# A change to a kernel

A Trainium2 kernel in raw Bass. Each change is traced through the code before it is run; then its result is given, and at the end why.

## The inputs

From the reference program:

~~~python
D_MODEL = 1024
BATCH = 1
SEQ = 256
DEPTH = 2
DEC_BATCH = 8
DEC_SEQ = 4
PAST_LEN = 1024
PAGE_SIZE = 128
N_EVEN = (DEPTH + 1) // 2
N_ODD = DEPTH // 2
D_FF = 2816
EPS = 1e-6
H_A = 8
DH_A = 64
H_IDX = 16
D_IDX = 64
TOPK_MAX = 256
IDX_Q_BLOCK = 64
H_B = 8
DH_B = 64
R_DECAY = 64
R_AAA = 64
R_GATE = 128
D_B_IN = 3 * H_B * DH_B + R_DECAY + R_AAA + R_GATE
LNX_EPS = 64e-5
H_C = 4
DK_C = 64
DV_C = 128
ROPE_BASE = 10000.0
H_D = 4
DK_D = 64
DV_D = 128
CONV_W = 4
CHUNK = 64
D_AB_IN = 3 * H_A * DH_A + H_IDX * D_IDX + D_IDX + H_IDX + D_B_IN
D_AB_OUT = H_A * DH_A + H_B * DH_B
D_CD_IN = 2 * H_C * DK_C + 2 * H_C * DV_C + 2 * H_D * DK_D + 2 * H_D * DV_D + 2 * H_D
D_CD_OUT = H_C * DV_C + H_D * DV_D
kernel_name = 'hybrid_dsa_rwkv7_retnet_mlstm_step'
F32 = jnp.float32
~~~

The reference program's inputs, by name, type and shape:

~~~text
x_prompt: float32 [1, 256, 1024]
x_sample: float32 [8, 4, 1024]
cache_k: float32 [1, 80, 128, 8, 64]
cache_v: float32 [1, 80, 128, 8, 64]
cache_kidx: float32 [1, 80, 128, 64]
state_rwkv: float32 [1, 8, 8, 64, 64]
state_shift: float32 [1, 8, 1792]
state_ret: float32 [1, 8, 4, 64, 128]
state_mlstm_C: float32 [1, 8, 4, 128, 64]
state_mlstm_n: float32 [1, 8, 4, 64]
state_mlstm_m: float32 [1, 8, 4]
state_conv: float32 [1, 8, 3, 512]
page_table: int32 [8, 8]
norm_g: float32 [2, 6, 1024]
ffn_wg: float32 [2, 2, 1024, 2816]
ffn_wu: float32 [2, 2, 1024, 2816]
ffn_wd: float32 [2, 2, 2816, 1024]
ab_w_in: float32 [1, 1024, 4432]
ab_w_out: float32 [1, 1024, 1024]
kidx_g: float32 [1, 64]
rwkv_mu: float32 [1, 1792]
rwkv_w0: float32 [1, 512]
rwkv_w2: float32 [1, 64, 512]
rwkv_a0: float32 [1, 512]
rwkv_a2: float32 [1, 64, 512]
rwkv_g2: float32 [1, 128, 512]
rwkv_kk: float32 [1, 512]
rwkv_ka: float32 [1, 512]
rwkv_rk: float32 [1, 8, 64]
rwkv_lnx_g: float32 [1, 512]
rwkv_lnx_b: float32 [1, 512]
cd_w_in: float32 [1, 1024, 3080]
cd_w_out: float32 [1, 1024, 1024]
ret_gn: float32 [1, 4, 128]
conv_w: float32 [1, 4, 512]
conv_b: float32 [1, 512]
mlstm_if_b: float32 [1, 2, 4]
mlstm_gn: float32 [1, 4, 128]
~~~

## The kernel

This version passes the check below. Parts that the changes do not touch are left out, as marked.

~~~python
from contextlib import ExitStack
import numpy as np
import concourse.bass as bass
from concourse import mybir
F32 = mybir.dt.float32
I32 = mybir.dt.int32
ALU = mybir.AluOpType
ACT = mybir.ActivationFunctionType
AX_X = mybir.AxisListType.X
P = 128
D_MODEL, D_FF = 1024, 2816
KT = D_MODEL // P
FT = D_FF // P
TP = 256
NB, TS = 8, 4
NS = NB * TS
NT = TP + NS
# ... lines 18 to 24 left out
class Chip:
    def __init__(self, nc, ctx, ins, outs):
# ... lines 27 to 35 left out
        sb, sem = self.sb, self.sem
# ... lines 37 to 45 left out
        self.ident = sb("ident", [P, P])
# ... lines 47 to 65 left out
        self.gate_scaled, self.up_scaled, self.silu_done, self.hidden_done = (
            sem(n) for n in ("gate_scaled", "up_scaled", "silu_done", "hidden_done"))
# ... lines 68 to 81 left out
    def sb(self, name, shape, dt=F32, ctx=None):
        return self.place(name, shape, dt, ctx)[0]
# ... lines 84 to 99 left out
    def store(self, eng, out, src):
        self.stores += 1
        eng.dma_start(out, src).then_inc(self.stored, 16)
# ... lines 103 to 130 left out
def act_mask(act, hi, a):
    return act.activation(hi, a, ACT.Copy)
# ... lines 133 to 185 left out
class Pre:
# ... lines 187 to 192 left out
    def act_high(self, act, n):
        c = self.c
        act.activation(c.xhi[:, n], c.x[:, n], ACT.Copy, scale=c.gains[:, self.gain, n:n + 1]).then_inc(c.xhi_made, 1)
    def act_square(self, act, n0, n1):
        act.activation(self.sq[:, n0:n1], self.c.x[:, n0:n1], ACT.Square).then_inc(self.c.x_sq, n1 - n0)
    def act_sd(self, act, bank):
        c = self.c
        act.wait_ge(c.pre_sum, self.nth + 1)
        act.activation(self.sd[:, :], bank[:, 0:NT], ACT.Sqrt, scale=1.0 / D_MODEL,
                       bias=c.eps[:, 0:1]).then_inc(c.pre_sd, 1)
# ... lines 203 to 224 left out
class Tail:
# ... lines 226 to 245 left out
    def act(self, act, bank):
# ... lines 247 to 249 left out
        act.activation(self.sd[:, :], bank[:, 0:NT], ACT.Sqrt, scale=f2 / D_MODEL,
                       bias=c.eps[:, 0:1] if f2 == 1 else c.eps[:, 1:2]).then_inc(c.post_sd, 1)
# ... lines 252 to 305 left out
def start_stage(c, gain, prefetch):
    loaded, gains_loaded = c.stage_sem("const_loaded"), c.stage_sem("gains_loaded")
# ... lines 308 to 317 left out
    def scalar(act):
        for t, n in ((c.ones, "ones"), (c.eps, "eps"), (c.ident, "ident"), (c.half_ones, "half_ones")):
            act.dma_start(t[:], c.ins[n]).then_inc(loaded, 16)
# ... lines 321 to 326 left out
        act.wait_ge(loaded, 64)
    def tensor(pe):
        pe.wait_ge(loaded, 64)
    def vector(dve):
# ... lines 331 to 336 left out
        dve.wait_ge(loaded, 64)
# ... lines 338 to 340 left out
def ffn_stage(c, f, pre, next_gain, prefetch):
    gain = 6 * (f // 2) + (1 if f % 2 == 0 else 5)
    gu, dn = c.ins["w_gu"][f], c.ins["w_down"][f]
    gate_scaled, up_scaled, silu_done, hidden_done = c.gate_scaled, c.up_scaled, c.silu_done, c.hidden_done
# ... lines 345 to 350 left out
        def sb(n, shape, dt=F32):
            return c.sb(f"{n}{f}", shape, dt, ctx=ctx)
# ... lines 353 to 409 left out
    def scalar(act):
        pre.act_sd(act, c.banks[6])
        with act.Fori(0, FT // 2) as i:
            for b in range(2):
                act.wait_ge(gate_scaled, i * 2 + (pairs0 + b + 1))
                act.activation(silu[:, b], gate[:, b], ACT.Silu).then_inc(silu_done, 1)
        tail.warm(act)
        for n in range(KT):
# ... lines 418 to 421 left out
            act.activation(yg[:, n], c.banks[4 + n % 2][:, 0:NT], ACT.Copy, scale=c.gains[:, gain, n:n + 1]).then_inc(y_done, 1)
        tail.act(act, c.banks[6])
    def vector(dve):
        def scale(u, i=0):
# ... lines 426 to 445 left out
        scale(0)
        scale(1)
# ... lines 448 to 450 left out
        for u in range(2, RING):
            scale(u)
            split_pair(c, dve, first, u + AHEAD)
            mask_hidden(u)
        with dve.Fori(1, loops) as i:
            for u in range(RING):
                scale(u, i)
                split_pair(c, dve, first, u + AHEAD, i)
                mask_hidden(u, i)
        for u in range(loops * RING, FT):
            scale(u)
# ... lines 462 to 472 left out
    def gpsimd(pool):
        with pool.Fori(0, FT // 2) as i:
            for b in range(2):
# ... lines 476 to 478 left out
                pool.wait_ge(silu_done, n)
# ... lines 480 to 493 left out
    def one(u, i=0):
# ... lines 495 to 546 left out
        mm = pe.matmul(c.banks[7][0:n, i:i + 1], c.rstd[0:1, t0:t0 + n], c.ones[0:1, 0:1], start=True, stop=True)
    mm.then_inc(rt_sum, 1)
def ab_in_stage(c, z, vtok, idx, pre):
# ... lines 550 to 556 left out
    def sync(sp):
        send_pair_loop(c, sp, stream, RING, 3)
        send_pairs(c, sp, stream, 16, 2)
        for dst, src in ((idx.kidg[:, :], "kidg"), (idx.cmask[:, :, :], "cmask"), (idx.nmask[:, :], "nmask"), (idx.nmask32[:, :], "nmask32"),
                         (idx.esel[:, :], "esel"), (idx.wmask[:, :, :], "wmask"), (idx.bsel[:, :, :], "bsel")):
            sp.dma_start(dst, c.ins[src]).then_inc(idx.par_loaded, 16)
# ... lines 563 to 573 left out
    def scalar(act):
# ... lines 575 to 584 left out
        for i, (t0, n) in enumerate(TOK):
            act.activation(rt[0:n, i:i + 1], c.banks[7][0:n, i:i + 1], ACT.Copy).then_inc(rt_ready, 1)
        for i, (t0, n) in enumerate(TOK):
# ... lines 588 to 592 left out
            act.activation(vtok[0:n, i], c.banks[4 + i][0:n, :], ACT.Copy, scale=rt[0:n, i:i + 1]).then_inc(v_done, 1)
# ... lines 594 to 603 left out
def rwkv_stage(c, z, vtok, ymix):
    nc = c.nc
    c.limit = nc.sbuf_top
    S = {}
# ... lines 608 to 612 left out
        S[n] = c.stage_sem(n + "_rk")
    with ExitStack() as ctx:
        def sb(n, shape):
            return c.sb(n + "_rk", shape, ctx=ctx)
# ... lines 617 to 634 left out
        spare = c.ring[:, :].rearrange("p s a k m -> p (s a k m)")
        AR = spare[:, 0:2 * HP * NP_].rearrange("p (a h n) -> p a h n", a=2, h=HP)
        BK = spare[:, 2 * HP * NP_:4 * HP * NP_].rearrange("p (h c a l) -> p h c a l", h=HP, c=CH, a=2)
        BKt = spare[:, 4 * HP * NP_:4 * HP * NP_ + CH * HP * P].rearrange("p (c h n) -> p c h n", c=CH, h=HP)
        G = c.down[:, :].rearrange("p s k m -> p (s k m)")[:, 0:CH * 2 * HP * P].rearrange("p (c q h n) -> p c q h n", c=CH, q=2, h=HP)
        av, Gt = c.xscratch2[:, 0:HP], c.xscratch2[:, HP:2 * HP]
        spare = z[:, 0:16].rearrange("p a t -> p (a t)")
        PW = [spare[:, o:o + CH * HP * L].rearrange("p (m l) -> p m l", l=L) for o in (0, CH * HP * L)]
        PWT = [spare[:, 2 * CH * HP * L:3 * CH * HP * L].rearrange("p (m l) -> p m l", l=L),
# ... lines 644 to 652 left out
        B = c.banks
# ... lines 654 to 662 left out
        def _(sp):
            for dst, src in ((par[:, 0:14 + 7 * HP], "rk_par"), (shiftT[:, :, :], "shiftT")):
                sp.dma_start(dst, c.ins[src]).then_inc(S["mix_loaded"], 16)
            for dst, src in ((wa2[:, :], "wa2"), (g2[:, :], "g2"), (seg[:, :], "seg"), (gmask[:, :, :], "gmask"), (amask[:, :, :], "amask"), (bmask[:, :], "bmask"),
                             (id2[:, :], "id2"), (pair_cols[:, :, :], "pair_cols"), (pair_rows[:, :, :], "pair_rows")):
                sp.dma_start(dst, c.ins[src]).then_inc(S["par_loaded"], 16)
# ... lines 669 to 682 left out
        def _(dve):
            def ln(ins):
                c.link(dve, "dve", ins)
# ... lines 686 to 825 left out
            dve.tensor_tensor(ymix[:, 4:8], e3, Gt[:, :, :], ALU.mult).then_inc(S["yn_done"], 1)
        @block.scalar
        def _(act):
# ... lines 829 to 832 left out
            for h in range(HP):
                act.wait_ge(S["lora_sum"], h + 1)
                act.activation(e1[:, h], B[h][:, 0:NT], ACT.Sigmoid, bias=w0[:, h:h + 1]).then_inc(S["lora_out"], 1)
            for h in range(HP):
                act.wait_ge(S["lora_sum"], HP + h + 1)
                act.activation(av[:, h], B[4 + h][:, 0:NT], ACT.Sigmoid, bias=a0[:, h:h + 1]).then_inc(S["lora_out"], 1)
            for h in range(HP):
                act.wait_ge(S["lora_sum"], 2 * HP + h + 1)
                act.activation(Gt[:, h], B[h][:, 0:NT], ACT.Copy).then_inc(S["lora_out"], 1)
# ... lines 842 to 849 left out
            act.activation(e2, e2, ACT.Exp, scale=-1.0).then_inc(S["w_done"], 1)
            act.wait_ge(S["zeroed"], 3)
            for c_ in range(CH):
                act.wait_ge(S["act_grp"], c_ + 1)
                n = L if c_ < 4 else NS
                for q in range(2):
                    lo = (1 - q) * 64
                    last = act.activation(U[lo:lo + n, c_, q], B[c_ % 3][lo:lo + n, 0:256].rearrange("p (h l) -> p h l", h=HP), ACT.Copy)
                last.then_inc(S["act_out"], 1)
            for c_ in range(CH):
                act.wait_ge(S["act_grp"], CH + c_ + 1)
                act.activation(BKt[:, c_], B[(CH + c_) % 3][:, :].rearrange("p (h l) -> p h l", h=HP), ACT.Copy).then_inc(S["act_out"], 1)
            n = 0
            for it in range(1, 6):
                src, dst = (it - 1) % 2, it % 2
                for g, (m0, m1) in enumerate(GROUPS[it > 1]):
# ... lines 866 to 868 left out
                    act.activation(PW[dst][:, m0:m1], B[g][:, 0:w].rearrange("p (m n) -> p m n", n=L), ACT.Copy).then_inc(S["pw_out"], 1)
                    if it < 5:
                        act.wait_ge(S["pwt_sum"], n)
                        act.activation(PWT[dst][:, m0:m1], B[3 + g][:, 0:w].rearrange("p (m n) -> p m n", n=L), ACT.Copy).then_inc(S["pwt_out"], 1)
            act.wait_ge(S["i0_sum"], 1)
            act.activation(I0[:, :, :, :], B[5][:, 0:256].rearrange("p (h a t) -> p h a t", h=HP, a=2), ACT.Copy).then_inc(S["i0_out"], 1)
            for c_ in range(CH):
                act.wait_ge(S["sa_sum"], c_ + 1)
                for q in range(2):
                    last = act.activation(U[half(q), c_, q], B[1][half(q), 0:256].rearrange("p (h l) -> p h l", h=HP), ACT.Copy)
# ... lines 879 to 881 left out
                act.activation(yT[:, :, c_ * L:c_ * L + n], B[2][:, 0:HP * n].rearrange("p (h t) -> p h t", h=HP), ACT.Copy).then_inc(S["y_out"], 1)
# ... lines 883 to 886 left out
            act.activation(rows8, B[4][0:8, 0:NT], ACT.Sqrt, scale=1.0 / 64, bias=c.eps[0:8, 3:4]).then_inc(S["var_sd"], 1)
        @block.tensor
        def _(pe):
# ... lines 890 to 908 left out
            for c_ in range(CH):
# ... lines 910 to 912 left out
                for q in range(2):
                    lo = (1 - q) * 64
                    for h in range(HP):
                        mm = pe.matmul(B[c_ % 3][lo:lo + n, h * L:h * L + L], v[:, h, c_ * L:c_ * L + n],
                                       c.ident[:, half(q)], start=True, stop=True)
                mm.then_inc(S["act_grp"], 1)
            pe.wait_ge(S["bk_done"], 1)
            for c_ in range(CH):
                pe.wait_ge(S["act_out"], CH + c_ - 2)
                for h in range(HP):
                    mm = pe.transpose(B[(CH + c_) % 3][:, h * P:h * P + P], BK[:, h, c_].rearrange("p a l -> p (a l)"), c.ident[:, :])
# ... lines 924 to 955 left out
            for it in range(1, 6):
                src, dst = (it - 1) % 2, it % 2
# ... lines 958 to 962 left out
                for g, (m0, m1) in enumerate(groups):
# ... lines 964 to 967 left out
                    for m in range(m0, m1):
                        for q in range(2):
                            mm = pe.matmul(B[g][half(q), (m - m0) * L:(m - m0) * L + L], PWT[src][half(q), m], PW[src][half(q), m], start=True, stop=True)
                    mm.then_inc(S["pw_sum"], 1)
                    if it < 5:
                        for m in range(m0, m1):
                            for q in range(2):
                                mm = pe.matmul(B[3 + g][half(q), (m - m0) * L:(m - m0) * L + L], PW[src][half(q), m], PWT[src][half(q), m], start=True, stop=True)
                        mm.then_inc(S["pwt_sum"], 1)
                n = n0
                for g, (m0, m1) in enumerate(groups):
# ... lines 979 to 984 left out
                    for m in range(m0, m1):
                        for q in range(2):
                            mm = pe.matmul(B[6 + n % 2][half(q), (m - m0) * L:(m - m0) * L + L], PW[dst][half(q), m], X[half(q), m], start=True, stop=True)
# ... lines 988 to 1001 left out
            for c_ in range(CH):
# ... lines 1003 to 1008 left out
                if c_ == 4:
                    pe.wait_ge(S["i0_out"], 1)
                    for h in range(HP):
                        for q in range(2):
                            mm = pe.matmul(B[0][q * 64:q * 64 + NS, h * L:h * L + L], I0[half(q), h, 0], c.ident[half(q), half(q)], start=True, stop=True)
# ... lines 1014 to 1033 left out
                for h, q in heads:
                    if 0 < c_ < 4:
                        mm = pe.matmul(B[2][half(q), h * n:h * n + n], ST[half(q), (c_ - 1) % 2, h], AR[half(q), 1, h, c_ * L:c_ * L + L], start=False, stop=True, skip_group_check=True)
                    if c_ == 4:
                        mm = pe.matmul(B[2][half(q), h * n:h * n + n], c.ident[half(q), half(q)], I0[half(q), h, 1], start=False, stop=True, skip_group_check=True)
# ... lines 1039 to 1085 left out
def dsa_stage(c, z, vtok, ymix, idx):
    nc = c.nc
    c.limit = nc.sbuf_top
    S = {n: c.stage_sem(n + "_ds") for n in (
        "ki_sq", "ki_sum", "ki_sd", "ki_done", "wi_sum", "wi_done", "qi_done", "qz_zero", "qz_done",
        "ip_sum", "ip_rel", "ip_acc", "is_sum", "is_rel", "is_used", "is_out",
        "tp_max", "tp_rep", "mp_done", "q_moved", "ts_max", "ts_rep", "ms_done",
        "sp_sum", "ri_done", "nb_done", "sp_exp", "pn_done", "pt_sum", "pt_out", "op_sum", "op_out",
        "ks_sum", "ks_out", "mb_sum", "mb_done", "ss_nb", "ss_exp", "ss_norm", "st_sum", "st_out", "pv_sum", "pv_out", "kv_used")}
    kv_landed = [c.stage_sem(f"kv_landed{i}") for i in range(6)]
    S["par_loaded"] = idx.par_loaded
    with ExitStack() as ctx:
        def sb(n, shape, dt=F32):
            return c.sb(n + "_ds", shape, dt, ctx=ctx)
# ... lines 1100 to 1104 left out
        spare = c.down[:, :].rearrange("p s k m -> p (s k m)")
        rel4 = spare[:, 0:4 * 512].rearrange("p (u n) -> p u n", u=4)
        rel = rel4[:, 0:3]
        sc = spare[:, 3 * 512:3 * 512 + 2 * KEYS].rearrange("p (g n) -> p g n", g=2)
        kisq, kisd = (spare[:, 3 * 512 + i * NT:3 * 512 + (i + 1) * NT] for i in range(2))
        ip, work = ymix[:, 4:6, 0:TP], z[:, 10:12, 0:TP]
# ... lines 1111 to 1113 left out
        above = ymix[0:NS, 4:8].rearrange("p a t -> p (a t)")[:, 0:KEYS]
# ... lines 1115 to 1137 left out
        def page_of(slot, j):
# ... lines 1139 to 1142 left out
            return two_pages[:, (j - 6) * 512:(j - 5) * 512] if j >= 6 else spare[:, PIECES[j]:PIECES[j] + 512]
        block = ctx.enter_context(nc.Block())
        B = c.banks
# ... lines 1146 to 1151 left out
        def _(sp):
            def load(src, b, slot, js=range(NPG)):
                for j in js:
                    sp.dma_start(page_of(slot, j),
                                 c.ins[src][bass.ds(idx.numbers[b][j], 1)].rearrange("a p n -> (a p) n")).then_inc(kv_landed[slot], 16)
            def load_halves(src, b, slots_of, used):
                for u in range(2):
                    sp.wait_ge(S["kv_used"], used - 1 + u)
                    for e in range(2):
                        load(src, b + e, slots_of[b + e], range(4 * u, 4 * u + 4))
# ... lines 1162 to 1194 left out
        def _(pe):
# ... lines 1196 to 1198 left out
            for t in range(2):
                pe.matmul(B[1][:, t * 16:t * 16 + 16], z[0:16, 31, t * P:t * P + P], c.ident[0:16, 0:16], start=True, stop=True)
# ... lines 1201 to 1244 left out
            def probs_out(h):
# ... lines 1246 to 1248 left out
                for kt in range(2):
                    for t in range(2):
                        mm = pe.transpose(B[2 + h % 2][:, kt * TP + t * P:kt * TP + t * P + P], pa[:, h % 2, t, kt * P:kt * P + P], c.ident[:, :])
# ... lines 1252 to 1279 left out
            for h in range(8):
# ... lines 1281 to 1287 left out
                for t in range(2):
                    mm = pe.matmul(out[t], c.ident[:, :], mp[:, t], start=False, stop=True, skip_group_check=True)
# ... lines 1290 to 1308 left out
            def weights_transposed(g):
                pe.wait_ge(S["ss_norm"], g + 1)
                for m in range(3):
# ... lines 1312 to 1314 left out
                    for j in range(4 * m, min(4 * m + 4, 9)):
                        w = P if j < 8 else NS
                        mm = pe.transpose(B[m][0:w, (j - 4 * m) * P:(j - 4 * m + 1) * P], sc[:, g, j * P:j * P + w], c.ident[:, :])
                    mm.then_inc(S["st_sum"], 1)
            def heads_transposed(g):
                pe.wait_ge(S["pv_out"], g + 1)
                pe.wait_ge(S["st_out"], 6)
                for h in range(HP):
                    mm = pe.transpose(B[g][:, h * P:h * P + P], pa_flat[:, g, h * P:h * P + P], c.ident[:, :])
# ... lines 1324 to 1343 left out
        def pt_out(act, h):
# ... lines 1345 to 1347 left out
            act.activation(pt[:, h % 2], B[2 + h % 2][:, :].rearrange("p (k n) -> p k n", k=2), ACT.Copy).then_inc(S["pt_out"], 1)
        @block.scalar
        def _(act):
            act.activation(kisq[:, :], ki, ACT.Square).then_inc(S["ki_sq"], 1)
            act.wait_ge(S["ki_sum"], 1)
            act.activation(kisd[:, :], B[0][:, 0:NT], ACT.Sqrt, scale=1.0 / 64, bias=c.eps[:, 0:1]).then_inc(S["ki_sd"], 1)
# ... lines 1354 to 1365 left out
            def keys_out(g):
                for ch, (c0, w) in enumerate(CHUNKS):
                    act.wait_ge(S["ks_sum"], 4 * g + 4)
                    act.activation(sc[:, g, c0:c0 + w], B[5 + ch][:, 0:w], ACT.Copy).then_inc(S["ks_out"], 1)
            def norm(h):
                act.wait_ge(S["ri_done"], h + 1)
                for t in range(2):
                    ins = act.activation(pa[:, h % 2, t], pa[:, h % 2, t], ACT.Copy, scale=ri[:, h % 2, t:t + 1])
                ins.then_inc(S["pn_done"], 1)
            for h in range(8):
# ... lines 1376 to 1378 left out
                for t in range(2):
                    ins = act.activation(pa[:, h % 2, t], B[h % 2][:, t * TP:(t + 1) * TP], ACT.Exp, scale=SCALE_A, bias=nb_[:, h % 2, t:t + 1],
# ... lines 1381 to 1389 left out
            for g in range(2):
                act.wait_ge(S["ss_nb"], g + 1)
                act.activation(sc[:, g], sc[:, g], ACT.Exp, scale=SCALE_A, bias=nbs[:, g:g + 1], accum_out=rss[:, g:g + 1]).then_inc(S["ss_exp"], 1)
            for n in range(6):
                g, m = n // 3, n % 3
                act.wait_ge(S["st_sum"], n + 1)
                if m < 2:
                    act.activation(pts[:, g, 4 * m:4 * m + 4], B[m][:, :].rearrange("p (j r) -> p j r", j=4), ACT.Copy).then_inc(S["st_out"], 1)
                else:
                    act.activation(pts[0:NS, g, 8], B[m][0:NS, 0:P], ACT.Copy).then_inc(S["st_out"], 1)
            for g in range(2):
                act.wait_ge(S["kv_used"], NB + 2 * g + 3)
                act.activation(pa_flat[:, g], B[5 + g][:, :], ACT.Copy).then_inc(S["pv_out"], 1)
        @block.vector
        def _(dve):
            def ln(ins):
                c.link(dve, "dve", ins)
# ... lines 1407 to 1460 left out
            def out(hp):
                dve.wait_ge(S["op_sum"], 2 * hp + 2)
                dve.tensor_copy(ymix[:, hp, 0:TP], B[4][:, 0:TP]).then_inc(S["op_out"], 1)
# ... lines 1464 to 1540 left out
            for g in range(2):
                dve.wait_ge(S["pv_sum"], g + 1)
                for h in range(8):
                    src = B[g][half(h % 2), (h // 2) * P:(h // 2) * P + P].rearrange("p (b h t) -> p b h t", b=4, h=8)
                    dve.tensor_copy(ymix[half(h % 2), h // 2, TP + 16 * g:TP + 16 * g + 16].rearrange("p (b t) -> p b t", t=TS), src[:, :, h])
def cd_in_stage(c, z, vtok, params, pre):
# ... lines 1547 to 1570 left out
    def scalar(act):
        pre.act_sd(act, c.banks[6])
        act.wait_ge(z_done, 1)
        params.load(c, act)
        act.wait_ge(rt_sum, 1)
        for i, (t0, n) in enumerate(TOK):
            act.activation(rt[0:n, i:i + 1], c.banks[7][0:n, i:i + 1], ACT.Copy).then_inc(rt_ready, 1)
        for w in range(2):
            for i, (t0, n) in enumerate(TOK):
# ... lines 1580 to 1584 left out
                act.activation(vtok[0:n, 3 * w + i], c.banks[4 + i][0:n, :], ACT.Copy, scale=rt[0:n, i:i + 1]).then_inc(v_done, 1)
# ... lines 1586 to 1596 left out
EXT = 3 + TP
class CdParams:
    def __init__(self, c, ctx):
        def sb(n, shape, src=None):
            t = c.sb(n + "_cm", shape, ctx=ctx)
            self.loads.append((t, src or n))
            return t
        self.loads = []
        self.loaded = c.stage_sem("cd_params_loaded")
        self.par = sb("par", [P, 8 + 4 * 5 + 2], "cd_par")
        self.ifb = sb("ifb", [4, 2])
        self.cs = sb("cs", [P, 2, NT])
        self.rot = sb("rot", [P, P])
        self.dmask, self.dms = sb("dmask", [P, 4, TP]), sb("dms", [NS, 4, NS])
        self.gq = sb("gq", [P, 2, NS])
        self.wS = sb("wS", [P, 3, 4])
        self.lmask, self.lms = sb("lmask", [P, TP]), sb("lms", [NS, NS])
        self.head_cols, self.head_rows = sb("head_cols", [P, 8, 8]), sb("head_rows", [P, 8, P])
        self.sel = sb("sel", [P, 4, P])
        self.selq = sb("selq", [4, 2, P])
        self.rows = sb("rows", [4, 2, NT])
        self.m0 = sb("m0", [4, 1 + NB])
        self.bm = sb("bm", [NS, NB])
        self.convT = sb("convT", [P, 4, NB, 3])
        self.n = len(self.loads)
    def load(self, c, eng):
        for t, src in self.loads:
            eng.dma_start(t[:], c.ins[src]).then_inc(self.loaded, 16)
def cd_mix_stage(c, z, vtok, ymix, params):
# ... lines 1626 to 1632 stand in the diff
        "mean_sum", "yc_done", "yc_sq", "var_sum", "var_sd", "var_rows", "var_all", "var_used", "gates_done", "padded")}
    with ExitStack() as ctx:
        def sb(n, shape, dt=F32):
            return c.sb(n + "_cm", shape, dt, ctx=ctx)
        p_ = params
        par, ifb, cs, rot, dmask, dms, gq, wS, lmask, lms = p_.par, p_.ifb, p_.cs, p_.rot, p_.dmask, p_.dms, p_.gq, p_.wS, p_.lmask, p_.lms
        head_cols, head_rows, sel, selq, rows, m0, bm, convT = p_.head_cols, p_.head_rows, p_.sel, p_.selq, p_.rows, p_.m0, p_.bm, p_.convT
        gn, tap, g4 = par[:, 0:8], par[:, 8:28].rearrange("p (a i) -> p a i", i=5), par[:, 28:30]
        spare = c.ring[:, :].rearrange("p s a k m -> p (s a k m)")
# ... lines 1642 to 1648 stand in the diff
        n0 = spare2[0:NB, 5376:5632]
# ... lines 1650 to 1656 stand in the diff
        g, gem_rows = g_rows[0:4], g_rows[:, 7]
        gx, gn_, ge, gb, gu, gM, gsc, gem, gws = (g[:, j] for j in range(9))
        negM_rows = sb("negM", [P, NT])
        negM = negM_rows[0:4]
        car, mnew = sb("car", [4, NB]), sb("mnew", [4, 1 + NB])
        scs = sb("scs", [NS, 8, NS])
        Es = sb("Es", [NS, 4, NS])
        kw, kws = sb("kw", [P, 3, 256]), sb("kws", [P, 3, 256])
        wt = sb("wt", [P, 3, 4])
        guT = sb("guT", [P, 3, 4])
        emj = sb("emj", [P, 4, NT])
        carp = sb("carp", [P, 4, NB])
        carb = sb("carb", [NB, 4])
        VB_rows = sb("VB", [P, 2, NB, P])
        KB_rows = sb("KB", [P, 4, NB, 64])
        VB, KB = VB_rows[0:NS], KB_rows[0:NS]
        hN = c.xscratch
        hd, hr = sb("hd", [P, NT]), sb("hr", [P, NT])
        yc, ysq = c.xscratch2, sb("ysq", [P, 8, NT])
        rows8 = hd[0:8, :]
# ... lines 1677 to 1680 left out
        B = c.banks
        vc, vd = vtok[:, 0:3], vtok[:, 3:6]
        Q, K, GC, OG = z[:, 0:2], z[:, 2:4], z[:, 4:8], z[:, 12:16]
# ... lines 1684 to 1687 left out
        def seqs(ap):
            return ap[..., TP:NT].rearrange("p (b t) -> p b t", t=TS)
        @block.sync
        def _(sp):
            for dst, src in ((n0[:, :], "n0"), (n0t[:, :, :], "n0t")):
                sp.dma_start(dst, c.ins[src]).then_inc(S["n_loaded"], 16)
            sp.dma_start(rs0, c.ins["rs0"]).then_inc(S["rs_loaded"], 16)
            sp.dma_start(c0t, c.ins["c0t"]).then_inc(S["c_loaded"], 16)
            sp.dma_start(c0, c.ins["c0"]).then_inc(S["c_loaded"], 16)
            sp.wait_ge(S["conv_out"], 2)
            c.store(sp, c.outs["conv"], clast[:, :, :])
            sp.wait_ge(S["gate_arg"], 1)
            c.store(sp, c.outs["m"], mnew[:, :])
            sp.wait_ge(S["rp_out"], 1)
            c.store(sp, c.outs["ret_p"], rsp[:, :, :])
            sp.wait_ge(S["rn_out"], 4)
            c.store(sp, c.outs["ret_s"], rs0)
            sp.wait_ge(S["cp_out"], 1)
            c.store(sp, c.outs["C_p"], csp[:, :, :])
            sp.wait_ge(S["cn_out"], 4)
            c.store(sp, c.outs["C_s"], c0)
            sp.wait_ge(S["n_out"], 2)
            c.store(sp, c.outs["n_p"], nsp[:, :])
            c.store(sp, c.outs["n_s"], n0[:, :])
            stores_done(c, sp)
        @block.gpsimd
        def _(pool):
            for pad in (negM_rows[:, :], gem_rows, VB_rows[:, :, :, :], kw[:, 2], KB_rows[:, :, :, :]):
                pool.memset(pad, 0.0).then_inc(S["padded"], 1)
            pool.wait_ge(S["padded"], 5)
            pool.memset(vd[NS:64, 2], 0.0).then_inc(S["padded"], 1)
# ... lines 1719 to 1725 stand in the diff
        def _(dve):
            def ln(ins):
                c.link(dve, "dve", ins)
            dve.wait_ge(params.loaded, 16 * params.n)
            ln(dve.tensor_scalar(gx, z[0:4, 17], ifb[:, 1:2], None, ALU.add))
            ln(dve.tensor_scalar(gn_, gx, -1.0, None, ALU.mult))
            dve.tensor_tensor(ge, gx, gn_, ALU.min).then_inc(S["gate_x"], 1)
            dve.tensor_scalar(gx, gx, 0.0, None, ALU.min)
            dve.tensor_scalar(gu, z[0:4, 16], ifb[:, 0:1], None, ALU.add)
            for i in range(4):
                dve.wait_ge(S["rot_sum"], i + 1)
                dve.tensor_tensor(tmp[:, 0], z[:, i], cs[:, 0], ALU.mult)
                ln(dve.tensor_tensor(tmp[:, 1], B[i][:, 0:NT], cs[:, 1], ALU.mult))
                dve.tensor_tensor(z[:, i], tmp[:, 0], tmp[:, 1], ALU.add).then_inc(S["rope_done"], 1)
                dve.wait_ge(S["rope_done"], i + 1)
            dve.tensor_tensor(qdec[:, :, :], Q[:, :, TP:NT], gq[:, :, :], ALU.mult).then_inc(S["qdec_done"], 1)
            dve.wait_ge(S["gate_ln"], 1)
            ln(dve.tensor_tensor(gx, gx, ge, ALU.subtract))
            ln(dve.tensor_tensor_scan(gb, rows[:, 0], gx, 0.0, ALU.mult, ALU.add))
            ln(dve.tensor_tensor(gu, gu, gb, ALU.subtract))
            ln(dve.tensor_copy(gn_, gu))
            dve.wait_ge(S["padded"], 2)
# ... lines 1748 to 1751 left out
            dve.tensor_tensor(seqs(gsc), m0[:, 1:].rearrange("p (b a) -> p b a", a=1).to_broadcast([4, NB, TS]), seqs(gM), ALU.subtract)
            ln(dve.tensor_tensor(gem, gb, gM, ALU.add))
            dve.tensor_scalar(gws[:, 0:TP], gu[:, 0:TP], gM[:, TP - 1:TP], None, ALU.subtract)
            dve.tensor_tensor(seqs(gws), seqs(gu), gM[:, SEQ::TS].rearrange("p (b a) -> p b a", a=1).to_broadcast([4, NB, TS]), ALU.subtract)
# ... lines 1756 to 1764 left out
            dve.wait_ge(S["padded"], 5)
# ... lines 1766 to 1776 left out
                dve.scalar_tensor_tensor(E[:, h, 0:TP], bk[:, 0:TP], guT[:, 0, h:h + 1], lmask[:, :], ALU.add, ALU.min)
                dve.scalar_tensor_tensor(E[:, h, TP:ST_COLS], bk[:, P:TP], guT[:, 1, h:h + 1], lmask[:, 0:P], ALU.add, ALU.min)
                dve.scalar_tensor_tensor(Es[:, h], bk[0:NS, TP:NT], guT[0:NS, 2, h:h + 1], lms[:, :], ALU.add, ALU.min).then_inc(S["e_arg"], 1)
            def ret_values(hp):
                if hp:
                    dve.wait_ge(S["rn_sum"], 1)
                for p_ in range(2):
                    h = 2 * hp + p_
                    last = dve.tensor_tensor(VB[:, p_], vc[0:NS, 2, h * P:h * P + P].rearrange("p (a e) -> p a e", a=1).to_broadcast([NS, NB, P]),
                                             bm[:, :].rearrange("p (b a) -> p b a", a=1).to_broadcast([NS, NB, P]), ALU.mult)
                last.then_inc(S["vb_done"], 1)
            def ret_update(hp):
                dve.wait_ge(S["rn_sum"], hp + 1)
                for m in range(2):
                    dve.scalar_tensor_tensor(rs0[:, 4 * m:4 * m + 4, hp], rs0[:, 4 * m:4 * m + 4, hp], g4[:, hp:hp + 1],
                                             B[6 + m][:, :].rearrange("p (b e) -> p b e", b=4), ALU.mult, ALU.add).then_inc(S["rn_out"], 1)
            def weigh_scores(h):
                dve.wait_ge(S["e_exp"], h + 1)
                dve.wait_ge(S["qk_sum"], h + 1)
                bk = B[4 + h % 2]
# ... lines 1797 to 1827 stand in the diff
            ret_update(1)
            weigh_scores(2)
            weigh_scores(3)
            dve.wait_ge(S["sq_sum"], 1)
            ln(dve.tensor_tensor(qsc[:, :, :], qk[:, 0:2, TP:NT], B[6][:, 0:2 * NS].rearrange("p (h n) -> p h n", h=2), ALU.mult))
            dve.wait_ge(S["n_loaded"], 32)
            for hp in range(2):
                last = dve.tensor_tensor(seqs_(qn[:, hp]), seqs_(qsc[:, hp]), n0t[:, :, hp:hp + 1].to_broadcast([P, NB, TS]), ALU.mult)
            last.then_inc(S["qsc_done"], 1)
            dve.wait_ge(S["wt_sum"], 1)
            dve.tensor_copy(carp[:, :, :], B[7][:, 16:16 + 4 * NB].rearrange("p (h b) -> p h b", h=4))
            dve.tensor_copy(carb[:, :], B[7][0:NB, 64:68])
            ln(dve.tensor_scalar(wt[:, 0:2], B[7][:, 0:8].rearrange("p (i h) -> p i h", i=2), 0.125, None, ALU.mult))
            ln(dve.tensor_scalar(wt[0:NS, 2], B[7][0:NS, 8:12], 0.125, None, ALU.mult))
            dve.wait_ge(S["kd_sum"], 1)
            for i, (t0, n) in enumerate(TOK):
                last = dve.tensor_tensor(kws[0:n, i].rearrange("p (h d) -> p h d", h=4),
                                         B[4 + i // 2][0:n, (i % 2) * 256:(i % 2) * 256 + 256].rearrange("p (h d) -> p h d", h=4),
                                         wt[0:n, i].rearrange("p (h a) -> p h a", a=1).to_broadcast([n, 4, 64]), ALU.mult)
            last.then_inc(S["kd_out"], 1)
# ... lines 1848 to 1852 left out
            dve.wait_ge(S["c_loaded"], 32)
# ... lines 1854 to 1866 left out
                dve.wait_ge(S["cn_sum"], h + 1)
                dve.tensor_tensor(c0[:, :, h], c0[:, :, h], B[bank][:, :].rearrange("p (b d) -> p b d", b=NB), ALU.add).then_inc(S["cn_out"], 1)
            for h in range(4, 8):
                dve.wait_ge(S["mean_sum"], h + 1)
                dve.scalar_tensor_tensor(yc[:, h], B[4 + h % 4][:, 0:NT], -1.0 / P, hN[:, h], ALU.mult, ALU.add).then_inc(S["yc_done"], 1)
            sample_state(0, 2)
            sample_state(1, 3)
            dve.wait_ge(S["n_sum"], 1)
            dve.tensor_tensor(n0[:, :], n0[:, :], B[1][0:NB, 0:256], ALU.add).then_inc(S["n_out"], 1)
            sample_state(2, 0)
            dve.wait_ge(S["var_sd"], 1)
            dve.reciprocal(rows8, rows8).then_inc(S["var_rows"], 1)
            sample_state(3, 2)
            for h in range(8):
                dve.wait_ge(S["var_all"], h + 1)
                dve.scalar_tensor_tensor(yc[:, h], yc[:, h], gn[:, h:h + 1], B[4 + h % 4][:, 0:NT], ALU.mult, ALU.mult).then_inc(S["var_used"], 1)
                dve.wait_ge(S["var_used"], h + 1)
                if h == 0:
                    dve.wait_ge(S["gates_done"], 8)
                last = dve.tensor_tensor(ymix[:, h], yc[:, h], ymix[:, h], ALU.mult)
# ... lines 1887 to 1895 stand in the diff
            act.activation(car[:, :], car[:, :], ACT.Exp).then_inc(S["gate_exp"], 1)
            for h in range(4):
                act.wait_ge(S["e_arg"], h + 1)
# ... lines 1899 to 1913 stand in the diff
            for h in range(4):
                act.wait_ge(S["emj_sum"], h + 1)
                act.activation(emj[:, h], B[h][:, 0:NT], ACT.Exp, scale=-1.0).then_inc(S["emj_out"], 1)
            for h in range(4):
                act.activation(ymix[:, 4 + h], OG[:, h], ACT.Sigmoid).then_inc(S["gates_done"], 1)
            act.wait_ge(S["cp_sum"], 1)
            act.activation(csp[:, :, :], B[0][:, 0:256].rearrange("p (h d) -> p h d", h=4), ACT.Copy).then_inc(S["cp_out"], 1)
            for h in range(4, 8):
                act.wait_ge(S["yc_done"], h + 1)
                act.activation(ysq[:, h], yc[:, h], ACT.Square).then_inc(S["yc_sq"], 1)
            act.wait_ge(S["var_sum"], 1)
            act.wait_ge(S["padded"], 8)
            act.activation(rows8, B[4][0:8, 0:NT], ACT.Sqrt, scale=1.0 / P, bias=c.eps[0:8, 2:3]).then_inc(S["var_sd"], 1)
            act.wait_ge(S["n_sum"], 1)
            act.wait_ge(S["n_out"], 1)
            act.activation(nsp[:, :], B[1][0:1, 256:512], ACT.Copy).then_inc(S["n_out"], 1)
        @block.tensor
        def _(pe):
            sg_ = dict(skip_group_check=True)
# ... lines 1933 to 1938 stand in the diff
                for o, w, s0, n in BLOCKS:
                    for p_ in range(2):
# ... lines 1941 to 1952 stand in the diff
            for h in range(4):
                if h >= 1:
                    pe.wait_ge(S["e_arg"], max(h - 1, 1))
                pe.matmul(B[6 + h % 2][:, 0:NT], sel[:, h], negM_rows[:, :], start=True, stop=True).then_inc(S["m_sum"], 1)
            pe.wait_ge(S["qdec_done"], 1)
            pe.wait_ge(S["rs_loaded"], 16)
            for hp in range(2):
                pe.wait_ge(S["s_out"], 2 * hp + 2)
                two = (2 * hp, 2 * hp + 1)
                v_ = {h: vc[:, :, h * P:h * P + P] for h in two}
                for h in two:
                    pe.matmul(B[h][:, 0:TP], v_[h][:, 0], scT[:, h, 0:TP], start=True, stop=False, **sg_)
                    pe.matmul(B[h][:, P:TP], v_[h][:, 1], scT[:, h, TP:ST_COLS], start=False, stop=True, **sg_)
                for h in two:
                    pe.matmul(B[h][:, TP:NT], v_[h][0:NS, 2], scs[:, h], start=False, stop=False, **sg_)
                for b in range(NB):
                    o = TP + b * TS
                    for h in two:
                        mm = pe.matmul(B[h][:, o:o + TS], rs0[half(h % 2), b, hp], qdec[half(h % 2), hp, b * TS:b * TS + TS], start=False, stop=True, **sg_)
                mm.then_inc(S["y_sum"], 2)
# ... lines 1973 to 1975 left out
                for i in range(2):
                    mm = pe.matmul(B[4][hf, hp * P:hp * P + P], kw[:, i, h * 64:h * 64 + 64], vc[:, i, h * P:h * P + P], start=(i == 0), stop=(i == 1))
            mm.then_inc(S["rp_sum"], 1)
            pe.wait_ge(S["e_arg"], 4)
            def ret_states(hp):
                pe.wait_ge(S["vb_done"], hp + 1)
                if hp:
                    pe.wait_ge(S["rn_out"], 2)
                for m in range(2):
                    for p_ in range(2):
                        h = 2 * hp + p_
                        mm = pe.matmul(B[6 + m][half(p_), :], kw[:, 2, h * 64:h * 64 + 64],
                                       VB_rows[:, p_, 4 * m:4 * m + 4].rearrange("p b e -> p (b e)"), start=True, stop=True)
                mm.then_inc(S["rn_sum"], 1)
            def query_keys(hp):
                if hp:
                    pe.wait_ge(S["a_done"], 2)
                for o, w, s0, n in BLOCKS:
                    for p_ in range(2):
# ... lines 1995 to 2004 stand in the diff
            ret_states(1)
            query_keys(1)
            pe.wait_ge(S["rn_out"], 4)
            pe.wait_ge(S["gate_exp"], 1)
            for hp in range(2):
                mm = pe.matmul(B[6][:, hp * NS:hp * NS + NS], selq[:, hp], gsc[:, TP:NT], start=True, stop=True)
            mm.then_inc(S["sq_sum"], 1)
            for i, (t0, n) in enumerate(TOK):
                mm = pe.matmul(B[7][0:n, 4 * i:4 * i + 4], gws[:, t0:t0 + n], c.ident[0:4, 0:4], start=True, stop=True)
            for h in range(4):
                mm = pe.matmul(B[7][:, 16 + h * NB:16 + h * NB + NB], sel[0:4, h], car[:, :], start=True, stop=True)
            mm = pe.matmul(B[7][0:NB, 64:68], car[:, :], c.ident[0:4, 0:4], start=True, stop=True)
            mm.then_inc(S["wt_sum"], 1)
            for h in range(4):
                pe.wait_ge(S["yc_done"], h + 1)
                pe.matmul(B[h][:, 0:NT], sel[:, h], gem_rows, start=True, stop=True).then_inc(S["emj_sum"], 1)
            pe.wait_ge(S["a_done"], 4)
            for i, (t0, n) in enumerate(TOK):
                for hp in range(2):
                    o = (i % 2) * 256 + hp * P
                    mm = pe.transpose(B[4 + i // 2][0:n, o:o + P], qk[:, 2 + hp, t0:t0 + n], c.ident[:, :])
            mm.then_inc(S["kd_sum"], 1)
            pe.wait_ge(S["qsc_done"], 1)
            pe.wait_ge(S["c_loaded"], 32)
            pe.wait_ge(S["emj_out"], 4)
            for hp in range(2):
# ... lines 2031 to 2037 left out
                for h, bn, l0, l1, l2 in sides:
                    pe.matmul(B[bn][:, 0:TP], l0, scT[:, 4 + h, 0:TP], start=True, stop=False, **sg_)
                    pe.matmul(B[bn][:, P:TP], l1, scT[:, 4 + h, TP:ST_COLS], start=False, stop=True, **sg_)
                for h, bn, l0, l1, l2 in sides:
                    pe.matmul(B[bn][:, TP:NT], l2, scs[:, 4 + h], start=False, stop=False, **sg_)
                for b in range(NB):
                    o = TP + b * TS
                    for h in two:
                        pe.matmul(B[2 * h][:, o:o + TS], c0t[half(h % 2), b, hp], qsc[half(h % 2), hp, b * TS:b * TS + TS], start=False, stop=True, **sg_)
                for h in two:
                    pe.matmul(B[2 * h + 1][:, TP:NT], c.ones[half(h % 2), :], qn[half(h % 2), hp], start=False, stop=True, **sg_).then_inc(S["num_sum"], 1)
            pe.wait_ge(S["padded"], 7)
# ... lines 2050 to 2081 left out
def out_stage(c, name, ymix, ymix_lo, gain, next_gain, prefetch):
# ... lines 2083 to 2110 left out
    def scalar(act):
        for k in range(KT):
            act_mask(act, c.xhi[:, k], ymix[:, k]).then_inc(ymix_high, 1)
        tail.warm(act)
        for n in range(KT):
# ... lines 2116 to 2122 left out
            act.activation(yg[:, n], c.banks[4 + n % 2][:, 0:NT], ACT.Copy, scale=c.gains[:, gain, n:n + 1]).then_inc(y_done, 1)
        tail.act(act, c.banks[6])
    def vector(dve):
        for k in range(KT):
            dve.wait_ge(ymix_high, k + 1)
            low_bits(dve, ymix_lo[:, k], ymix[:, k], c.xhi[:, k]).then_inc(ymix_split, 1)
# ... lines 2129 to 2143 left out
def program(nc, ins, outs):
    with ExitStack() as ctx:
# ... lines 2146 to 2163 left out
        with ExitStack() as mixer:
            z = c.sb("z", [P, 32, NT], ctx=mixer)
            vtok = c.sb("vtok", [P, 3, 512], ctx=mixer)
            ymix, ymix_lo = c.two_types("ymix", [P, KT, NT], mixer)
            with ExitStack() as attention:
                idx = IndexKeys(c, attention)
                together(nc, start, ffn0, ab_in_stage(c, z, vtok, idx, pre))
                dsa_stage(c, z, vtok, ymix, idx)
            rwkv_stage(c, z, vtok, ymix)
            c.end_stage()
            c.limit = c.below_whi
            ab_out, pre = out_stage(c, "ab_out", ymix, ymix_lo, 3, 4, ffn_prefetch(1))
        ffn1, pre = ffn_stage(c, 1, pre, 6, ffn_prefetch(2))
        ffn2, pre = ffn_stage(c, 2, pre, 8, pair_prefetch("w_cd"))
        with ExitStack() as mixer:
            z = c.sb("z2", [P, 18, NT], ctx=mixer)
            vtok = c.sb("vtok2", [P, 6, 512], ctx=mixer)
            ymix, ymix_lo = c.two_types("ymix2", [P, KT, NT], mixer)
            with ExitStack() as mix:
                params = CdParams(c, mix)
                together(nc, ab_out, ffn1, ffn2, cd_in_stage(c, z, vtok, params, pre))
                cd_mix_stage(c, z, vtok, ymix, params)
            c.limit = c.below_whi
            cd_out, pre = out_stage(c, "cd_out", ymix, ymix_lo, 9, 10, ffn_prefetch(3))
# ... lines 2188 to 2218 left out
    same = (s_ < NS) & (t < NS) & (s_ // TS == t // TS)
# ... lines 2220 to 2242 left out
def lay_out_cd(m, i):
# ... lines 2244 to 2256 left out
    taps = np.concatenate([i["conv_w"][0].reshape(4, 4, P).transpose(2, 1, 0), i["conv_b"][0].reshape(4, P).T[:, :, None]], 2)
    m["cd_par"] = np.ascontiguousarray(np.concatenate([i["ret_gn"][0].T, i["mlstm_gn"][0].T, taps.reshape(P, 20), g4], 1))
# ... lines 2259 to 2272 left out
    last = np.concatenate([TP - 1 - np.arange(TP), np.tile(TS - 1 - np.arange(TS), P // TS)]).reshape(3, P).T
# ... lines 2274 to 2286 left out
    m["convT"] = np.ascontiguousarray(i["state_conv"][0].reshape(NB, 3, 4, P).transpose(3, 2, 0, 1))
# ... lines 2288 to 2293 left out
def lay_out(i):
# ... lines 2295 to 2298 left out
    m["ident"] = np.eye(P, dtype=np.float32)
# ... lines 2300 to 2349 left out
~~~

## The check

Each version is built for the chip and then run in the instruction-level simulator with its race detector on. The run must end, and the outputs must be finite and agree with the reference within bounds. A version can fail by a data race, a semaphore race, a deadlock, NaN or inf, wrong values, a read of memory that it has not written, or a refusal by the build. The simulator fills memory that was never written with NaN and refuses most reads of bytes that still belong to an earlier tile.

## Change 1, to the kernel above

~~~diff
--- before.py
+++ after.py
@@ -1626,7 +1626,7 @@
     nc = c.nc
     c.limit = nc.sbuf_top
     S = {n: c.sem(n + "_cm") for n in (
-        "n_loaded", "rs_loaded", "c_loaded", "rot_sum", "rope_done", "qdec_done", "ext_pad", "conv_out", "conv_done", "silu_done",
+        "n_loaded", "rs_loaded", "c_loaded", "rot_sum", "rope_done", "qdec_done", "taps_done", "conv_out", "conv_sum", "silu_done",
         "gate_x", "gate_e", "gate_ln", "gate_arg", "gate_exp", "m_done", "s_sum", "s_out", "kt_sum", "kt_out", "y_sum", "y_out", "rp_sum", "rp_out",
         "vb_done", "rn_sum", "rn_out", "gut_sum", "m_sum", "e_arg", "e_exp", "qk_sum", "a_done", "emj_sum", "emj_out", "sq_sum", "qsc_done",
         "wt_sum", "wt_out", "kd_sum", "kd_out", "num_sum", "h_done", "cp_sum", "cp_out", "kb_done", "cn_sum", "cn_out", "n_sum", "n_out",
@@ -1642,7 +1642,7 @@
         rs0 = spare[:, 0:2048].rearrange("p (b h e) -> p b h e", b=NB, h=2)
         c0t = spare[:, 2048:4096].rearrange("p (b h e) -> p b h e", b=NB, h=2)
         c0 = spare[:, 4096:6144].rearrange("p (b h d) -> p b h d", b=NB, h=4)
-        ext = spare[:, 6144:6144 + 4 * 315].rearrange("p (a n) -> p a n", a=4)
+        taps = spare[:, 6144:8192].rearrange("p (a i n) -> p a i n", a=4, i=4)
         spare2 = c.down[:, :].rearrange("p s k m -> p (s k m)")
         scT = spare2[:, 0:8 * ST_COLS].rearrange("p (h n) -> p h n", h=8)
         E = spare2[:, 8 * ST_COLS:12 * ST_COLS].rearrange("p (h n) -> p h n", h=4)
@@ -1650,7 +1650,6 @@
         n0t = sb("n0t", [P, NB, 2])
         tmp = sb("tmp", [P, 2, NT])
         qdec, qsc, qn = sb("qdec", [P, 2, NS]), sb("qsc", [P, 2, NS]), sb("qn", [P, 2, NS])
-        cacc = sb("cacc", [P, 4, NT])
         qk = sb("qk", [P, 4, NT])
         clast = sb("clast", [P, 4, 3 * (1 + NB)])
         g_rows = sb("g", [P, 9, NT])
@@ -1719,7 +1718,6 @@
             pool.wait_ge(S["padded"], 6)
             pool.memset(vd[64:P, 2], 0.0).then_inc(S["padded"], 1)
             pool.wait_ge(S["padded"], 7)
-            pool.memset(ext[:, :, 0:3], 0.0).then_inc(S["ext_pad"], 1)
             pool.wait_ge(S["h_done"], 4)
             pool.memset(hd[:, :], 0.0).then_inc(S["padded"], 1)
         @block.vector
@@ -1797,31 +1795,10 @@
                 dve.scalar_tensor_tensor(scT[:, 4 + h], bk[:, 0:ST_COLS], 0.125, E[:, h], ALU.mult, ALU.mult)
                 dve.scalar_tensor_tensor(scs[:, 4 + h], bk[0:NS, ST_COLS:ST_COLS + NS], 0.125, Es[:, h], ALU.mult, ALU.mult).then_inc(S["a_done"], 1)
             ret_values(0)
-            dve.wait_ge(S["ext_pad"], 1)
-            es = ext[:, :, EXT:].rearrange("p a (b t) -> p a b t", t=7)
-            dve.tensor_copy(ext[:, :, 3:EXT], z[:, 8:12, 0:TP])
-            for a in range(4):
-                dve.tensor_copy(es[:, a, :, 0:3], convT[:, a])
-                last = dve.tensor_copy(es[:, a, :, 3:7], seqs(z[:, 8 + a]))
-            ln(last)
-            dve.tensor_copy(clast[:, :, 0:3], ext[:, :, TP:EXT]).then_inc(S["conv_out"], 1)
-            for a in range(4):
-                last = dve.tensor_copy(clast[:, a, 3:].rearrange("p (b t) -> p b t", t=3), es[:, a, :, 4:7])
-            last.then_inc(S["conv_out"], 1)
-            for i in range(4):
-                for a in range(4):
-                    for dst, src in ((cacc[:, a, 0:TP], ext[:, a, 3 - i:3 - i + TP]), (seqs(cacc[:, a]), es[:, a, :, 3 - i:7 - i])):
-                        if i == 0:
-                            last = dve.tensor_scalar(dst, src, tap[:, a, 3:4], tap[:, a, 4:5], ALU.mult, ALU.add)
-                        else:
-                            last = dve.scalar_tensor_tensor(dst, src, tap[:, a, 3 - i:4 - i], dst, ALU.mult, ALU.add)
-                if i < 3:
-                    ln(last)
-            last.then_inc(S["conv_done"], 1)
+            weigh_scores(0)
+            weigh_scores(1)
             ret_update(0)
             ret_values(1)
-            weigh_scores(0)
-            weigh_scores(1)
             for h in range(4):
                 dve.wait_ge(S["mean_sum"], h + 1)
                 dve.scalar_tensor_tensor(yc[:, h], B[h][:, 0:NT], -1.0 / P, hN[:, h], ALU.mult, ALU.add).then_inc(S["yc_done"], 1)
@@ -1887,9 +1864,23 @@
             ln(last)
         @block.scalar
         def _(act):
+            act.wait_ge(params.loaded, 16 * params.n)
+            for a in range(4):
+                for i in range(4):
+                    last = act.activation(taps[:, a, i], c.ident[:, :], ACT.Copy, scale=tap[:, a, 3 - i:4 - i])
+                last.then_inc(S["taps_done"], 1)
             act.wait_ge(S["gate_x"], 1)
             c.link(act, "act", act.activation(ge, ge, ACT.Exp))
             act.activation(ge, ge, ACT.Ln, bias=c.ones[0:4, 0:1]).then_inc(S["gate_ln"], 1)
+            for a in range(4):
+                act.wait_ge(S["conv_sum"], a + 1)
+                act.activation(qk[:, a], B[4 + a][:, 0:NT], ACT.Silu, bias=tap[:, a, 4:5]).then_inc(S["silu_done"], 1)
+            act.activation(clast[:, :, 0:3], z[:, 8:12, TP - 3:TP], ACT.Copy).then_inc(S["conv_out"], 1)
+            for a in range(4):
+                last = act.activation(clast[:, a, 3:].rearrange("p (b t) -> p b t", t=3), seqs(z[:, 8 + a])[:, :, 1:TS], ACT.Copy)
+            last.then_inc(S["conv_out"], 1)
+            for h in range(4):
+                act.activation(ymix[:, h], GC[:, h], ACT.Silu).then_inc(S["gates_done"], 1)
             act.wait_ge(S["gate_arg"], 1)
             act.activation(gsc[:, TP:NT], gsc[:, TP:NT], ACT.Exp)
             act.activation(gws, gws, ACT.Exp)
@@ -1899,15 +1890,10 @@
                 act.activation(E[:, h], E[:, h], ACT.Exp)
                 act.activation(Es[:, h], Es[:, h], ACT.Exp).then_inc(S["e_exp"], 1)
             for h in range(4):
-                act.activation(ymix[:, h], GC[:, h], ACT.Silu).then_inc(S["gates_done"], 1)
-            for h in range(4):
                 act.wait_ge(S["y_sum"], h + 1)
                 act.activation(hN[:, h], B[h][:, 0:NT], ACT.Copy).then_inc(S["y_out"], 1)
             act.wait_ge(S["rp_sum"], 1)
             act.activation(rsp[:, :, :], B[4][:, 0:256].rearrange("p (h e) -> p h e", h=2), ACT.Copy).then_inc(S["rp_out"], 1)
-            act.wait_ge(S["conv_done"], 1)
-            for a in range(4):
-                act.activation(qk[:, a], cacc[:, a], ACT.Silu).then_inc(S["silu_done"], 1)
             for h in range(4):
                 act.wait_ge(S["yc_done"], h + 1)
                 act.activation(ysq[:, h], yc[:, h], ACT.Square).then_inc(S["yc_sq"], 1)
@@ -1933,6 +1919,15 @@
             pe.wait_ge(params.loaded, 16 * params.n)
             for i in range(4):
                 pe.matmul(B[i][:, 0:NT], rot[:, :], z[:, i], start=True, stop=True).then_inc(S["rot_sum"], 1)
+            for a in range(4):
+                x, out = z[:, 8 + a], B[4 + a]
+                pe.wait_ge(S["taps_done"], a + 1)
+                pe.matmul(out[:, 0:NT], taps[:, a, 0], x, start=True, stop=False, **sg_)
+                for i in range(1, 4):
+                    pe.matmul(out[:, i:TP], taps[:, a, i], x[:, 0:TP - i], start=False, stop=False, **sg_)
+                    pe.matmul(seqs(out)[:, :, i:TS], taps[:, a, i], seqs(x)[:, :, 0:TS - i], start=False, stop=False, **sg_)
+                    mm = pe.matmul(seqs(out)[:, :, 0:i], taps[:, a, i], convT[:, a, :, 3 - i:3], start=False, stop=(i == 3), **sg_)
+                mm.then_inc(S["conv_sum"], 1)
             BLOCKS = ((0, TP, 0, P), (TP, P, P, P), (ST_COLS, NS, TP, NS))
             pe.wait_ge(S["rope_done"], 4)
             for hp in range(2):
@@ -1941,12 +1936,14 @@
                         mm = pe.matmul(B[2 * hp + p_][0:n, o:o + w], K[half(p_), hp, s0:s0 + n], Q[half(p_), hp, s0:s0 + w], start=True, stop=True)
                         if s0 == TP:
                             mm.then_inc(S["s_sum"], 1)
+            pe.wait_ge(S["silu_done"], 2)
             for i, (t0, n) in enumerate(TOK):
                 for hp in range(2):
                     o = (i % 2) * 256 + hp * P
                     mm = pe.transpose(B[4 + i // 2][0:n, o:o + P], K[:, hp, t0:t0 + n], c.ident[:, :])
             mm.then_inc(S["kt_sum"], 1)
             pe.wait_ge(S["gate_arg"], 1)
+            pe.wait_ge(S["silu_done"], 4)
             for i, (t0, n) in enumerate(TOK):
                 mm = pe.matmul(B[7][0:n, 4 * i:4 * i + 4], gu[:, t0:t0 + n], c.ident[0:4, 0:4], start=True, stop=True)
             mm.then_inc(S["gut_sum"], 1)
@@ -1995,10 +1992,9 @@
                         mm = pe.matmul(B[4 + p_][0:n, o:o + w], qk[half(p_), 2 + hp, s0:s0 + n], qk[half(p_), hp, s0:s0 + w], start=True, stop=True)
                         if s0 == TP:
                             mm.then_inc(S["qk_sum"], 1)
-            ret_states(0)
-            pe.wait_ge(S["silu_done"], 4)
             pe.wait_ge(S["rp_out"], 1)
             query_keys(0)
+            ret_states(0)
             for h in range(4):
                 pe.wait_ge(S["y_out"], h + 1)
                 pe.matmul(B[h][:, 0:NT], c.ones[:, :], hN[:, h], start=True, stop=True).then_inc(S["mean_sum"], 1)
~~~

### Trace

1. The hunks in order.
 - Semaphores: `ext_pad` and `conv_done` become `taps_done` and `conv_sum`, so the count is unchanged.
 - Ring: `ext` (columns 6144 to 7404) becomes `taps` (6144 to 8192, four channel groups by four taps by 128).
 - `cacc` is removed.
 - gpsimd: the `ext` memset goes.
 - vector: the convolution goes, and `weigh_scores(0)` and `(1)` move ahead of `ret_update(0)`.
 - scalar: it builds `taps`, applies Silu from B[4..7] into `qk`, writes `clast`, and makes `ymix[:, 0:4]` earlier. The old Silu calls go.
 - tensor: convolution matmuls go into B[4..7]. Waits `silu_done` 2 and 4 stand before the reuse of those banks, and `query_keys(0)` moves before `ret_states(0)`.

2. Does `taps` fit? 4·4·128 = 2048 columns end it at 8192. The ring is split as `p s a k m`. The allocation is left out. The RWKV stage takes `BKt` up to 4·HP·NP_ + CH·HP·P. With HP = 4, CH = 5 and NP_ apparently 5·64 = 320, that is 5120 + 2560 = 7680. A slot of a pair of 8 × 128 tiles is 2048 columns, so a ring holding 7680 is at least 8192. The slot size is inferred, but the total lands exactly. `c0` ends at 6144, so it does not touch `taps`. Removing `cacc` only frees SBUF.

3. Who may still own the ring bytes? Sync already writes `rs0` into the ring by DMA at the start of this block without a wait, so the stage relies on the preceding block having finished. The first activation reads `c.ident`, loaded in the start stage, and `tap`, part of `par`. It follows `act.wait_ge(params.loaded, 16 * params.n)`.

4. Convolution arithmetic. The old form reads `ext[3-i+t]` with tap 3-i, which is x[t-i]. The new `taps[:, a, i]` is the diagonal of `tap[:, a, 3 - i:4 - i]`.
 - i=0: all of 0:288 is written with tap 3.
 - i=1: out 1:256 takes x 0:255. The sequences take positions 1:4 from 0:3, and position 0 from `convT` 2:3.
 - i=2: out 2:256 takes x 0:254. Positions 2:4 take 0:2, and positions 0:2 take `convT` 1:3.
 - i=3: out 3:256 takes x 0:253. Position 3 takes 0, and positions 0:3 take `convT` 0:3.

 The old `es[3-i+t]` gives `convT[3-i+t]` for t < i, the same entries. The prefill left edge got zeros before and gets nothing now. The bias, formerly added at i=0, is now `bias=tap[:, a, 4:5]` inside Silu. The shapes agree: [P, 8, i] on both sides.

5. Accumulation flags. Only the first matmul of each bank has `start=True`, and it covers columns 0:288. The Trainium skill's PSUM page says `first_mm` clears the bank's bits and sets those it writes, and a later matmul without it adds where the bit is set. All later columns lie within 0:288. The banks are handled one after another, so no second start falls inside an open group. Only the i=3 `convT` matmul has stop; could the read be refused for the rest? `skip_group_check` is set, and `stop` has no effect on hardware by that page. The retention matmul over `B[h][:, 0:TP]` likewise leaves columns 0:P without a stop and is then read.

6. Operands. `taps`, `z` and `convT` are fp32 in SBUF with 128 partitions. The output is PSUM within one 2 KiB bank (288·4 = 1152 bytes). ScalarE may read PSUM. A diagonal matmul also multiplies zeros by other partitions, so a NaN would spread; `z[:, 8:12]` was consumed whole by the old code and `convT` is a full load. `seqs(out)` indexes with an ellipsis on the bank object; whether `B[4 + a]` is a handle or an access pattern is left out, a small unknown.

7. First use of B4..B7. Rotations take B0..B3. Each conv group waits `taps_done` a+1; ScalarE raises it after four activations without waiting on PE. `conv_sum` a+1 precedes the ScalarE read of B[4+a] while PE writes a different bank. The key transposes use `B[4 + i // 2]`, hence B4 and B5, behind `silu_done` 2. The `gu` transpose uses B7 behind `silu_done` 4, and the later `m_sum` loop uses B6 and B7 after that same wait. No overlap remains.

8. Early cycles? ScalarE waits `gate_x`, which VectorE raises needing only params. ScalarE then raises `gate_ln` before its first `conv_sum` wait. PE's conv needs `taps_done`, already raised. VectorE's rope needs `rot_sum`, issued before the conv. PE waits `rope_done` 4, then `silu_done` 2, then `gate_arg`. The Silu calls do not wait on `gate_arg`, so the chain is open-ended.

9. `clast`. Old prefill columns `ext[TP:EXT]` are x[253:256]; new ones are `z[:, 8:12, TP - 3:TP]`. Old `es[4:7]` is x[1:4]; new is `[:, :, 1:TS]`. Two increments of `conv_out` meet sync's wait for 2. Both come from the strict FIFO of ScalarE, the last one after all the copies.

10. Is VectorE's new order stuck? `weigh_scores(0)` waits `e_exp` 1 and `qk_sum` 1. `qk_sum` needs `query_keys(0)`, which waits `rp_out` 1. That needs ScalarE past `e_arg` 4, `y_sum` 4 and `rp_sum`. PE gives these once `s_out` 4, `qdec_done` and the key copy are done. Part of that VectorE code is left out, but the printed `e_arg` and score helpers stand ahead of `ret_values(0)`. Nothing there needs `rn_sum`. After `weigh_scores(1)`, VectorE waits `rn_sum` 1 in `ret_update(0)`. PE issues `ret_states(0)` right after `query_keys(0)` with `vb_done` 1 already raised. With the old PE order `ret_states(0)` came first; either works.

11. Orders lost by moving `query_keys(0)` before the `vb_done` wait. It writes B4 and B5. B4 was last read by ScalarE for `rsp`, covered by `rp_out`. B5 held key transposes. No ScalarE line copies them, so VectorE does, and PE has waited `e_arg` 4. The `kw` operands of the `rp_sum` matmuls also come from that copy; the exact wait is left out. `qk` is covered by `silu_done` 4, passed earlier on PE. `query_keys(1)` still waits `a_done` 2, and `ret_states(0)` uses B6 and B7 after `e_arg` 4.

12. Later parts. Means wait `y_out`. `ret_states(1)` waits `vb_done` 2 and `rn_out` 2, which VectorE raises before its `mean_sum` waits. `ret_update(1)` follows. VectorE's read of `qk` comes after `sq_sum`, raised by PE after its `silu_done` wait. `gates_done` still totals 4 + 4 = 8. `ymix[:, 0:4]` is written earlier; no printed line uses it as scratch here, though some aliases are left out. On gpsimd, `padded` keeps its counts, and nothing waits on the removed semaphores.

13. Weighing: no fault was found. The riskiest new access is the reuse of B4 to B7 after the conv, closed by `pe.wait_ge(S["silu_done"], 2)` and `pe.wait_ge(S["silu_done"], 4)`. The remaining doubt is the unseen ring size, unseen aliases and the bank indexing. The forecast is a pass.

Verdict before the run: it passes the check (chance of passing: 88 in 100).

### Result

The version passed the check.

## Why change 1 passed

A near version failed with a data race:

~~~text
RaceCondition: Serialization hazard (Pool instruction with Q7 core 0 writing SBUF partitions 64-79 then Pool instruction with Q7 core 4 writing SBUF partitions 64-79): the earlier instruction is Pool instruction #223 and engine Pool is only synchronized with Pool instructions through #222 when the current instruction issues; two Q7 cores both reading, or both writing, the same 16 SBUF partitions at the same time can corrupt data and hang the Pool engine (seen on trn2 hardware). Make the Pool engine wait for the earlier instruction's completion before it issues the current one.
Earlier instruction:
[cut]
~~~

From that version to this one:

~~~diff
--- before.py
+++ after.py
@@ -1718,4 +1718,5 @@
             pool.wait_ge(S["padded"], 6)
             pool.memset(vd[64:P, 2], 0.0).then_inc(S["padded"], 1)
+            pool.wait_ge(S["padded"], 7)
             pool.wait_ge(S["h_done"], 4)
             pool.memset(hd[:, :], 0.0).then_inc(S["padded"], 1)
~~~

The easiest place to break is the Pool stream. The change removes the `ext[:, :, 0:3]` memset, so `pool.wait_ge(S["padded"], 7)` looks orphaned. It now guards the next memset.

`pool.memset(vd[64:P, 2], 0.0)` starts at partition 64. By the settled rule that cores are counted from the operand's start, core 0 writes partitions 64-79. `pool.memset(hd[:, :], 0.0)` starts at 0, so core 4 writes 64-79. The message's rule is that two cores must not write the same 16 partitions at once, even though `vd` and `hd` are different tensors. The `padded` count reaches 7 at the `vd[64:P, 2]` memset (5 + 1 + 1), so the kept wait covers exactly that instruction.

The near version differs only by lacking this wait. Its message names core 0 then core 4 on 64-79, with Pool synchronized only through #222. Pool instruction #223 is the `vd[64:P, 2]` memset: the only line that differs is the wait for that memset's count, and its start at partition 64 puts core 0 on 64-79. `h_done` did not supply the order.

The convolution holds too. Each bank's first matmul starts over columns 0:NT, the later taps stay inside that range, and B4 to B7 are reused only behind `silu_done` 2 and 4.

The trace in hindsight. The forecast was right, but the deciding Pool hazard was never examined. Step 12 says only that "`padded` keeps its counts", which is true (5 + 1 + 1 + 1 = 8). It does not look at the neighbours of the removed memset or at their start partitions. Steps 4, 5 and 7 soundly close the tap arithmetic, the accumulation and the bank reuse. One slip in step 10: after naming `e_arg` 4, `y_sum` 4 and `rp_sum` it says that PE gives these, but `e_arg` is raised by VectorE's `scalar_tensor_tensor` lines. The conclusion of that step stands, since those lines come before `ret_values(0)`. Steps 2, 6, 10, 11 and 12 leaned partly on left-out lines: the ring size, the type of the bank object, unseen VectorE code, the wait behind `kw`, and aliases of `ymix`. The simulator pass settles those doubts for the check, the indexing of `seqs(out)` included; it settles nothing about the chip.

To carry over. When a Pool memset is removed between two others, compare the start partitions of the memsets left adjacent.
